# A change to a kernel

A Trainium2 kernel in raw Bass. Each change is traced through the code before it is run; then its result is given, and at the end why.

## The inputs

From the reference program:

~~~python
D_MODEL = 2048
BATCH = 1
SEQ = 256
DEPTH = 2
PLE_DIM = 256
D_FF = 4 * D_MODEL
NORM_EPS = 1e-6
ROPE_THETA = 500000.0
ROPE_FRACTION = 4
QBLK = 128
A_WIDTH = D_MODEL // 2
A_DV = 128
A_HEADS = A_WIDTH // A_DV
A_DC = A_DV // 2
A_IN = 3 * A_WIDTH
DIFF_SUBLN_EPS = 1e-5
B_WIDTH = D_MODEL // 2
B_HEAD = 64
B_HEADS = B_WIDTH // B_HEAD
DECAY_LORA = max(32, int(round(1.8 * D_MODEL ** 0.5 / 32)) * 32)
AAA_LORA = max(32, int(round(1.8 * D_MODEL ** 0.5 / 32)) * 32)
GATE_LORA = max(32, int(round(0.6 * D_MODEL ** 0.8 / 32)) * 32)
B_IN = 3 * B_WIDTH + DECAY_LORA + AAA_LORA + GATE_LORA
LNX_EPS = 64e-5
AB_IN = A_IN + B_IN
C_HEADS = 16
C_HEAD_DIM = D_MODEL // C_HEADS
C_KV_HEADS = 4
C_REP = C_HEADS // C_KV_HEADS
C_WIDTH = C_HEADS * C_HEAD_DIM
IDX_HEADS = 16
IDX_DIM = 64
TOPK_MAX = 256
LN_EPS = 1e-6
C_IN = C_WIDTH + 2 * C_KV_HEADS * C_HEAD_DIM + IDX_HEADS * IDX_DIM + IDX_DIM + IDX_HEADS
kernel_name = 'hybrid_diffattn_rwkv7_dsa_block'
~~~

The reference program's inputs, by name, type and shape:

~~~text
x: float32 [1, 256, 2048]
p: float32 [2, 1, 256, 256]
positions: int32 [1, 256]
mix_pre_g: float32 [2, 2048]
mix_post_g: float32 [2, 2048]
mlp_pre_g: float32 [2, 2048]
mlp_post_g: float32 [2, 2048]
w_mlp_up: float32 [2, 2048, 8192]
w_mlp_down: float32 [2, 8192, 2048]
w_ple_proj: float32 [2, 256, 2048]
w_ple_gate: float32 [2, 2048, 2048]
ple_post_g: float32 [2, 2048]
ab_w_in: float32 [1, 2048, 6592]
ab_w_out: float32 [1, 2048, 2048]
diff_lq1: float32 [1, 64]
diff_lk1: float32 [1, 64]
diff_lq2: float32 [1, 64]
diff_lk2: float32 [1, 64]
diff_subln_g: float32 [1, 128]
rwkv_mu: float32 [1, 3520]
rwkv_w0: float32 [1, 1024]
rwkv_w2: float32 [1, 96, 1024]
rwkv_a0: float32 [1, 1024]
rwkv_a2: float32 [1, 96, 1024]
rwkv_g2: float32 [1, 256, 1024]
rwkv_k_k: float32 [1, 1024]
rwkv_k_a: float32 [1, 1024]
rwkv_r_k: float32 [1, 16, 64]
rwkv_lnx_g: float32 [1, 1024]
rwkv_lnx_b: float32 [1, 1024]
c_w_in: float32 [1, 2048, 4176]
c_w_out: float32 [1, 2048, 2048]
idx_k_g: float32 [1, 64]
idx_k_b: float32 [1, 64]
~~~

## The kernel

This version passes the check below. Parts that the changes do not touch are left out, as marked.

~~~python
from contextlib import ExitStack, contextmanager
import math
import numpy as np
import concourse.bass as bass
from concourse import mybir
F32 = mybir.dt.float32
F32R = mybir.dt.float32r
BF16 = mybir.dt.bfloat16
I32 = mybir.dt.int32
ALU = mybir.AluOpType
ACT = mybir.ActivationFunctionType
AX = mybir.AxisListType
P = 128
T = 256
TT = T // P
D = 2048
# ... lines 17 to 36 left out
W = 512
# ... lines 38 to 42 left out
    for st in plan:
# ... lines 44 to 51 left out
        self.eng, self.sem, self.n, self.extra = eng, sem, 0, 0
# ... lines 53 to 63 left out
def build(nc, A, plan=FULL):
# ... lines 65 to 67 left out
    def sem(name):
        if name not in sems:
            sems[name] = ctx.enter_context(nc.semaphore(name))
        return sems[name]
# ... lines 72 to 100 left out
    st2 = at("st2", [P, 8], F32, 119.6875)
    rstd_m = at("rstd_m", [P, TT], F32, 119.71875)
    rstd_h = at("rstd_h", [P, TT], F32, 119.75)
    lam = at("lam", [P, 4], F32, 119.78125)
    first_half = at("first_half", [P, 6], F32, 119.8125)
    m = at("m", [P, TT, D], F32, 120)
    gpost = at("gpost", [P, D], F32, 136)
    hid = at("hid", [P, 2, TT, W], F32, 144)
    hTh = at("hTh", [P, KT, T], F32R, 152)
    hTl = at("hTl", [P, KT, T], F32R, 168)
    wple = at("wple", [P, 2, D], F32, 184)
    pT = at("pT", [P, 2, T], F32, 200)
    pin = at("pin", [P, TT, PLE], F32, 202)
    gate = at("gate", [P, TT, W], F32, 144)
    za = at("za", [P, TT, A_IN], F32, 120)
    zb = at("zb", [P, TT, B_IN], F32, 144)
    zprev = at("zprev", [P, 2, TT, W], F32, 171.5)
    mu = at("mu", [P, 2, W], F32, 179.5)
    qkT = at("qkT", [P, 2, T], F32, 183.5)
    sm = at("sm", [P, 2, 3 * P], F32, 185.5)
    pe_ = at("pe_", [P, 2, 3 * P], F32, 188.5)
    at_ = at("at_", [P, 3 * P], F32, 191.5)
    atT = at("atT", [P, 3, P], F32, 193)
    cau3 = at("cau3", [P, 3 * P], F32, 194.5)
    rt = at("rt", [P, 4, 64], F32, 196)
    lqk = at("lqk", [P, 4, A_DC], F32, 197)
    mx = at("mx", [P, 4, 4], F32, 198)
    subg = at("subg", [P, A_DV], F32, 118.5)
    r16 = at("r16", [P, 16], F32, 118.4375)
    asq = at("asq", [P, TT, AW], F32, 64)
    posi = at("posi", [P, TT], I32, 144)
    posf = at("posf", [P, TT], F32, 144.125)
    freq = at("freq", [P, 24], F32, 144.25)
    angle = at("angle", [P, 96], F32, 144.5)
    lw = at("lw", [P, TT, BW], F32, 183.5)
    av = at("av", [P, TT, BW], F32, 191.5)
    gv = [at(f"gv{tt}", [P, BW], F32, (179.5, 199.5)[tt]) for tt in range(TT)]
    kkv = at("kkv", [P, TT, BW], F32, 171.5)
    kk0 = za[:, :, AW:3 * AW].rearrange("p t (f c) -> p t f c", f=2)[:, :, :, 0:W]
    p_kk = at("p_kk", [P, BW], F32, 199.5)
    kk_sq = at("kk_sq", [P, BW], F32, 199.5)
    w2 = at("w2", [P, BW], F32, 48)
    a2 = at("a2", [P, BW], F32, 52)
    g2 = at("g2", [P, 2, BW], F32, 56)
    p_ka = at("p_ka", [P, BW], F32, 72)
    p_rk = at("p_rk", [P, BW], F32, 76)
    lnx_g = at("lnx_g", [P, BW], F32, 48)
    lnx_b = at("lnx_b", [P, BW], F32, 52)
    rkr = at("rkr", [P, TT, BW], F32, 56)
    loraT = at("loraT", [P, 4, T], F32, 203.5)
    ex1 = at("ex1", [P, TT, BW], F32, 80)
    ex2 = at("ex2", [P, TT, BW], F32, 88)
    bon = at("bon", [P, TT, B_HEADS], F32, 118)
    nrm = at("nrm", [P, TT, B_HEADS], F32, 118.125)
    WL = at("WL", [P, 8, 4], F32, 118.25)
    XT = [[at(f"{n}T{tt}", [P, 8, P], F32, (80 + 4 * i, (124, 128, 136, 140)[i])[tt])
           for i, n in enumerate(("A", "B", "K", "R"))] for tt in range(TT)]
    tmp_set = [[at(f"{n}{s}", [P, 4, P], F32, 96 + 2 * i + 8 * s) for i, n in
                enumerate(("MT", "Ti", "Y1"))] for s in range(2)]
    NT = at("NT", [P, 16, P], F32, 16)
    PT = at("PT", [P, 16, P], F32, 24)
    QT = at("QT", [P, 16, P], F32, 32)
    TTi = at("TTi", [P, 16, P], F32, 40)
    Xs = at("Xs", [P, BW], F32, 183.5)
    Us = at("Us", [P, BW], F32, 187.5)
    ST = at("ST", [P, 8, P], F32, 203.5)
    GAIN = {"ab_in": 0, "c_in": 1, "mlp0": 2, "mlp1": 3}
    def w_chunks(w, Q):
        v = w.rearrange("(Q q k p) n -> Q q p k n", q=4, k=4, p=P)
        return [v[Q, q] for q in range(4)]
    order = []
    for st_ in plan:
        order += {"ab": ["ab_in", "ab_out"], "c": ["c_in", "c_out"]}.get(st_, [st_])
    width = lambda st: C_W if st == "c_in" else W
    nxt = {a: (order[i + 1] if i + 1 < len(order) else None) for i, a in enumerate(order)}
    prv = {a: (order[i - 1] if i else None) for i, a in enumerate(order)}
    read_out = {"ab_in": ("ev_ab_in", 1, 12), "ab_out": ("m_out", 1, 3), "c_in": ("ev_c_in", 1, 8),
                "c_out": ("m_out", 1, 3), "mlp0": ("ev_dn", 1, 15), "mlp1": ("ev_dn", 1, 15),
                "ple0": ("ev_ple", 1, 3), "ple1": ("ev_ple", 1, 3)}
    updates = lambda st: st != order[0] and not st.endswith("_out")
# ... lines 181 to 187 stand in the diff
    for kind in ("xT", "xT_hi", "xT_lo"):
        counts[kind] = lambda st: 8
    for kind in ("sq_done", "hT", "hT_hi", "hT_lo", "ev_up", "ev_dn"):
        counts[kind] = lambda st: 16 if st.startswith("mlp") else 0
    for kind, n_ in (("gated", 4), ("emb", 4), ("ev_ple", 4), ("ple_in", 32), ("pT_mm", 1), ("pT", 1)):
        counts[kind] = lambda st, n_=n_: n_ if st.startswith("ple") else 0
    def mark(kind, st, v):
        before = order[:order.index(st)] if st in order else order
        return sem(kind), sum(counts[kind](a) for a in before) + v
    landed = [sem(f"landed{q}") for q in range(4)]
    hi_ready, lo_ready = sem("hi_ready"), sem("lo_ready")
    mm_used = sem("mm_used")
    def load_slab(sp, s, w, col, n, first=False):
        for q in range(4):
            if not first:
                sp.wait_ge(lo_ready, 4 * s - 3 + q)
            sp.dma_start(raw[:, q, :, 0:n], w[q][:, :, bass.ds(col, n)]).then_inc(landed[q], 16)
    def split_hi(act, s, q, n=W, fresh=False):
        act.wait_ge(landed[q], 16 * (s + 1))
        if not fresh:
            act.wait_ge(mm_used, 4 * s + q - 1)
        act.activation(whi[:, q % 2, :, 0:n], raw[:, q, :, 0:n], ACT.Copy).then_inc(hi_ready, 1)
    def split_lo(dve, s, q, n=W):
        dve.wait_ge(hi_ready, 4 * s + q + 1)
        dve.tensor_tensor(wlo[:, q % 2, :, 0:n], raw[:, q, :, 0:n], whi[:, q % 2, :, 0:n].bitcast(F32),
                          ALU.subtract).then_inc(lo_ready, 1)
    def mm_slab(pe, s, par_, n=W, free=None, before=None, lhs=(uTh, uTl)):
        if free:
            pe.wait_ge(*free)
        for q in range(4):
            if before:
                before(q)
            pe.wait_ge(lo_ready, 4 * s + q + 1)
            for k in range(4):
                for tt in range(TT):
                    o = bank[2 * par_ + tt][:, 0:n]
                    xh = lhs[0][:, 4 * q + k, tt * P:(tt + 1) * P]
                    xl = lhs[1][:, 4 * q + k, tt * P:(tt + 1) * P]
                    hi, lo = whi[:, q % 2, k, 0:n], wlo[:, q % 2, k, 0:n]
                    pe.matmul(o, xh, hi, start=(q == 0 and k == 0), stop=False)
                    pe.matmul(o, xh, lo, start=False, stop=False)
                    last = pe.matmul(o, xl, hi, start=False, stop=(q == 3 and k == 3))
            last.then_inc(mm_used, 1)
    def T_pe(pe, st, src, ready, b):
        for pr in range(2):
            g = 2 * b + pr
            if g >= 4:
                pe.wait_ge(*mark("xT_lo", st, g - 3))
            if g == 3 and st == order[0]:
                pe.wait_ge(sem("gpre_ready"), 1)
            if g == 3 and st.startswith("ple"):
                pe.wait_ge(*mark("pT", st, 1))
            for kk in range(2):
                for tt in range(TT):
                    if pr == 0 and kk == 0:
                        pe.wait_ge(*ready(tt, b))
                    c = (2 * pr + kk) * P
                    last = pe.transpose(bank[4 + g % 4][:, (2 * kk + tt) * P:(2 * kk + tt + 1) * P],
                                        src(tt, b)[:, c:c + P], ident[:])
            last.then_inc(sem("xT"), 1)
    def T_act(act, st, b, gain=None):
        for pr in range(2):
            g = 2 * b + pr
            act.wait_ge(*mark("xT", st, g + 1))
            for kk in range(2):
                k = 2 * g + kk
                sc = 1.0 if gain is None else gpre[:, gain, k:k + 1]
                last = act.activation(uTh[:, k, :], bank[4 + g % 4][:, kk * T:(kk + 1) * T], ACT.Copy, scale=sc)
            last.then_inc(sem("xT_hi"), 1)
    def T_dve(dve, st, b, gain=None):
        for pr in range(2):
            g = 2 * b + pr
            dve.wait_ge(*mark("xT_hi", st, g + 1))
            for kk in range(2):
                k = 2 * g + kk
                x = bank[4 + g % 4][:, kk * T:(kk + 1) * T]
                if gain is None:
                    last = dve.tensor_tensor(uTl[:, k, :], x, uTh[:, k, :].bitcast(F32), ALU.subtract)
                else:
                    last = dve.scalar_tensor_tensor(out=uTl[:, k, :], in0=x, scalar=gpre[:, gain, k:k + 1],
                                                    in1=uTh[:, k, :].bitcast(F32), op0=ALU.mult,
                                                    op1=ALU.subtract)
            last.then_inc(sem("xT_lo"), 1)
    def pe_first(pe, st, s, par_, src, ready, n=W, free=None):
        T_pe(pe, st, src, ready, 0)
        def before(q):
            for b in {0: (1,), 1: (), 2: (2, 3), 3: ()}[q] if st == "ab_out" else (q + 1,) if q < 3 else ():
                T_pe(pe, st, src, ready, b)
            pe.wait_ge(*mark("xT_lo", st, 2 * q + 2))
        mm_slab(pe, s, par_, n, free, before)
    def act_first(act, st, s, n, gain, squares=None):
        for b in range(4):
            if squares and st != order[0]:
                squares(b)
            T_act(act, st, b, gain)
            if b == 0 and st == order[0]:
                split_hi(act, s, 1, n, True)
            if squares and st == order[0]:
                squares(b)
            if b >= 2:
                split_hi(act, s, b, n)
    last_junk = [None]
    def square(act, x, total, signal, i, prev=None):
        prev = prev or last_junk[0]
        if prev:
            act.wait_ge(*prev)
        last_junk[0] = (signal, i)
        return act.activation(junk[:], x, ACT.Square, accum_out=total).then_inc(signal, 1)
    def h_src(tt, b):
        return h[:, tt, b * W:(b + 1) * W]
    def h_squares(act, st):
        def squares(b):
            for tt in range(TT):
# ... lines 301 to 309 stand in the diff
        link(dve.tensor_scalar(y.bitcast(I32), x.bitcast(I32), 1, None, ALU.logical_shift_right))
        link(dve.tensor_scalar(y.bitcast(I32), y.bitcast(I32), -1.0, float(0x5F3759DF), ALU.mult, ALU.add))
        for i in range(3):
            link(dve.tensor_tensor(t, y, y, ALU.mult))
            link(dve.scalar_tensor_tensor(out=t, in0=t, scalar=-0.5, in1=x, op0=ALU.mult, op1=ALU.mult))
            last = dve.scalar_tensor_tensor(out=y if i < 2 else x, in0=t, scalar=1.5, in1=y, op0=ALU.add,
                                            op1=ALU.mult)
            if i < 2:
                link(last)
        return last
    def rstd_from(dve, link, src, out_, n, eps):
        link(dve.tensor_reduce(out_, src, AX.X, ALU.add))
        link(dve.tensor_scalar(out_, out_, 1.0 / n, eps, ALU.mult, ALU.add))
        return rsqrt(dve, link, out_)
    def h_update(dve, link, st, prev, b):
        if b == 0:
# ... lines 326 to 356 stand in the diff
            h_update(dve, link, st, prev, 0)
            h_update(dve, link, st, prev, 1)
        T_dve(dve, st, 0, gain)
        split_lo(dve, s, 1, n)
        T_dve(dve, st, 1, gain)
        for b in (2, 3):
            T_dve(dve, st, b, gain)
            split_lo(dve, s, b, n)
        if gain is not None:
            dve.wait_ge(*mark("h_sq", st, 8))
            rstd_from(dve, link, hss[:], rstd_h[:], D, NORM_EPS).then_inc(sem("rstd"), 1)
    def prologue(fn, eng, st):
        if st == order[0]:
            fn(eng, base[st], 0, width(st), *((True,) if fn is split_hi else ()))
        elif prv[st].endswith("_in"):
            for q in range(2):
                fn(eng, base[st], q, width(st))
    def free_of(st, i):
        if i >= 2:
            return mark(read_out[st][0], st, read_out[st][1] * (i - 1))
        if prv[st] is None:
            return None
        name, by, v = read_out[prv[st]]
        return mark(name, prv[st], by * (v + i))
    N_CONSTS = 7
    HALF_A, HALF_C = A_DC // 8, C_HD // 8
    chain = sem("pool_chain")
    def pool_setup(pool):
        n = [0]
        def link(ins):
            ins.then_inc(chain, 1)
            n[0] += 1
            pool.wait_ge(chain, n[0])
        def keep(ap, pattern, cm, base_, op=ALU.is_ge, fill=0.0):
            return pool.affine_select(out=ap, in_=ap, compare_op=op, fill=fill, base=base_, pattern=pattern,
                                      channel_multiplier=cm)
        link(pool.memset(ident[:], 0.0))
        keep(ident[:], [[-1, P]], 1, 0, ALU.not_equal, 1.0).then_inc(sem("consts"), 1)
        link(pool.memset(m_su[:], 1.0))
        v = m_su[:].rearrange("p (j c) -> p j c", c=CH)
        link(keep(v, [[-CH, 2], [0, CH]], 1, 0))
        keep(v, [[CH, 2], [1, CH]], -1, -1).then_inc(sem("consts"), 1)
        link(pool.memset(m_ui[:], 1.0))
        v = m_ui[:].rearrange("p (j c) -> p j c", c=CH)
        link(keep(v, [[-CH, 2], [0, CH]], 1, 0))
        keep(v, [[CH, 2], [1, CH]], -1, 0).then_inc(sem("consts"), 1)
        link(pool.memset(m_l1[:], 0.0))
        v = m_l1[:].rearrange("p (j c) -> p j c", c=2)[:, :, 1:2]
        keep(v, [[-2, P // 2], [0, 1]], 1, 0, ALU.not_equal, 1.0).then_inc(sem("consts"), 1)
        link(pool.memset(m_lvt[:], 0.0))
        for i in range(6):
            b = 1 << i
            v = m_lvt[:, i, :].rearrange("p (j c) -> p j c", c=2 * b)[:, :, 0:b]
            link(pool.memset(v, 1.0))
            link(keep(v, [[-2 * b, P // (2 * b)], [0, b]], 1, -b))
            link(keep(v, [[2 * b, P // (2 * b)], [0, b]], -1, 2 * b - 1))
        pool.memset(st2[:, 6:7], 0.0).then_inc(sem("consts"), 1)
        link(pool.memset(causal[:], 0.0))
        keep(causal[:, P:T], [[-1, P]], 1, 0, ALU.is_ge, NEG).then_inc(sem("consts"), 1)
        pool.memset(st2[:, 7:8], 0.0).then_inc(sem("consts"), 1)
        for half, f0 in ((HALF_A, 0), (HALF_C, HALF_A)):
            for j in range(half):
                v = np.float32(THETA) ** (-(np.float32(j) * np.float32(2.0) / np.float32(2 * half)))
                pool.memset(freq[:, f0 + j:f0 + j + 1], float(np.float32(v))).then_inc(sem("freqs"), 1)
        with nc.allow_non_contiguous_dma(reason="256 positions"):
            pool.dma_start(posi[:], A["positions"][0].rearrange("(t p) -> p t", p=P)).then_inc(sem("pos_in"), 16)
    def act_setup(act):
        act.wait_ge(sem("gpre_T"), 1)
        act.activation(gpre[:], bank[7][:, 0:4 * KT], ACT.Copy).then_inc(sem("gpre_ready"), 1)
        act.wait_ge(sem("gpre_ready"), 1)
    def dve_setup(dve, link):
        dve.wait_ge(sem("gpre_ready"), 1)
    def step(fn, eng, s, st, nn, done, n=None, mid=None, skip=False, last=False):
        n = n or width(st)
        if not skip:
            fn(eng, s, 2, n)
            fn(eng, s, 3, n)
        if mid:
            mid()
        if nn:
# ... lines 437 to 443 left out
    def next_width(st):
        return width(nxt[st]) if nxt[st] and not st.endswith("_in") else None
# ... lines 446 to 465 left out
    def mlp_pe(pe, l, Q):
        st = f"mlp{l}"
# ... lines 468 to 472 left out
        if first:
            pe_first(pe, st, s, par_(0), h_src, h_ready(st), W, free_of(st, 0))
# ... lines 475 to 490 left out
    def mlp_act(act, l, Q):
        st = f"mlp{l}"
        first = isinstance(Q, int) and Q == 0
        final = isinstance(Q, int) and Q == 3
        for r in range(8):
# ... lines 496 to 506 left out
            def squares():
                act.wait_ge(*mark("ev_dn", f"mlp{l}", 4 * Q + j + 1))
                for tt in range(TT):
                    square(act, m[:, tt, j * W:(j + 1) * W], ssq[:, tt, j:j + 1], *mark("m_sq", st, 2 * j + tt + 1))
# ... lines 511 to 515 left out
        st = f"mlp{l}"
# ... lines 517 to 534 left out
    def ple_pe(pe, l):
        st = f"ple{l}"
# ... lines 537 to 544 left out
        for j in range(4):
            s = base[st] + j
            if j == 0:
                pe_first(pe, st, s, s % 2, h_src, h_ready(st), W, free_of(st, 0))
# ... lines 549 to 556 left out
    def ple_act(act, l):
        st = f"ple{l}"
# ... lines 559 to 561 left out
        for j in range(4):
            s = base[st] + j
            def sigmoid():
# ... lines 565 to 569 left out
                for tt in range(TT):
                    square(act, m[:, tt, j * W:(j + 1) * W], ssq[:, tt, j:j + 1], *mark("m_sq", st, 2 * j + tt + 1))
            step(split_hi, act, s, st, W if j < 3 else next_width(st), sigmoid, skip=(j == 0), last=(j == 3))
    def ple_dve(dve, link, l):
        st = f"ple{l}"
# ... lines 575 to 585 left out
    def out_act(act, st):
# ... lines 587 to 589 left out
        for j in range(4):
            s = base[st] + j
            def keep():
# ... lines 593 to 595 left out
                for tt in range(TT):
                    square(act, bank[2 * (s % 2) + tt][:], ssq[:, tt, j:j + 1], *mark("m_sq", st, 2 * j + tt + 1))
                for tt in range(TT):
                    last = act.activation(m[:, tt, j * W:(j + 1) * W], bank[2 * (s % 2) + tt][:], ACT.Copy)
                last.then_inc(sem("m_out"), 1)
# ... lines 601 to 621 left out
    def tr_pe(pe, name, groups, banks, first_waits=()):
        for w in first_waits:
            pe.wait_ge(*w)
        for g, items in enumerate(groups):
            if g >= len(banks):
                o = g - len(banks)
                pe.wait_ge(sem(f"{name}_out{o % 2}"), o // 2 + 1)
            for i, x in enumerate(items):
# ... lines 630 to 632 left out
    def tr_out(eng, name, outs, banks, me):
        for g, (o, rows, c0, c1) in enumerate(outs):
            if g % 2 == me:
# ... lines 636 to 638 left out
                ins.then_inc(sem(f"{name}_out{me}"), 1)
    def tr_all(eng, name, n):
        for me in range(2):
            if (n + 1 - me) // 2:
                eng.wait_ge(sem(f"{name}_out{me}"), (n + 1 - me) // 2)
# ... lines 644 to 652 left out
        for tt in range(TT):
# ... lines 654 to 665 left out
        link(dve.scalar_tensor_tensor(out=kq, in0=ang, scalar=-1.0, in1=ang, op0=ALU.mult, op1=ALU.max))
# ... lines 667 to 686 left out
    def ab_in_pe(pe):
        st, b = "ab_in", base["ab_in"]
        ev = sem("ev_ab_in")
        for i, (_, _, n) in enumerate(ab_slabs):
            if i == 0:
                pe_first(pe, st, b, b % 2, h_src, h_ready(st), W, free_of(st, 0))
# ... lines 693 to 708 left out
    def ab_in_act(act):
        st, b = "ab_in", base["ab_in"]
        prologue(split_hi, act, st)
        act_first(act, st, b, W, GAIN[st], h_squares(act, st))
        for i, (dst, col, n) in enumerate(ab_slabs):
# ... lines 714 to 750 left out
    def ab_in_pool(pool):
        for i, n in enumerate(("diff_lq1", "diff_lk1", "diff_lq2", "diff_lk2")):
# ... lines 753 to 758 left out
        for i, (_, col, n) in enumerate(ab_slabs[R0:]):
# ... lines 760 to 786 left out
        for tt in range(TT):
# ... lines 788 to 802 left out
        for tt in range(TT):
# ... lines 804 to 839 left out
    def ab_in_dve(dve, link):
        st, b = "ab_in", base["ab_in"]
        prologue(split_lo, dve, st)
        h_first(dve, link, st, b, W, GAIN[st], prv[st])
        for i, (_, _, n) in enumerate(ab_slabs):
# ... lines 845 to 907 left out
        for tt, cols, _ in PARTS3:
# ... lines 909 to 922 left out
        for tt, cols, _ in PARTS3:
# ... lines 924 to 930 left out
        for tt, cols, _ in PARTS3:
# ... lines 932 to 942 left out
        for tt, cols, _ in PARTS3:
# ... lines 944 to 964 left out
        for tt, _, n in PARTS3:
# ... lines 966 to 986 left out
        for tt in range(TT):
# ... lines 988 to 1016 left out
        for tt in range(TT):
# ... lines 1018 to 1022 left out
        for tt in range(TT):
# ... lines 1024 to 1061 left out
        for tt in range(TT):
# ... lines 1063 to 1114 left out
        for tt in range(TT):
# ... lines 1116 to 1123 left out
        for tt in range(TT):
# ... lines 1125 to 1240 left out
        for tt in range(TT):
# ... lines 1242 to 1245 left out
        for tt in range(TT):
# ... lines 1247 to 1261 left out
        link(dve.scalar_tensor_tensor(out=t1[:], in0=av[:], scalar=-1.0, in1=over_t(p_ka), op0=ALU.add, op1=ALU.mult))
        link(dve.scalar_tensor_tensor(out=kv, in0=t1[:], scalar=1.0, in1=kv, op0=ALU.add, op1=ALU.mult))
# ... lines 1264 to 1270 left out
        for tt in range(TT):
# ... lines 1272 to 1279 left out
        for tt in range(TT):
# ... lines 1281 to 1377 left out
    mb = at("mb", [P, TT, T], F32, 184)
# ... lines 1379 to 1397 left out
    def c_side_pe(pe, t):
        if t == T_QI:
            pe.wait_ge(sem("qi_roped"), 1)
            for g in range(4):
                for j, hp in enumerate((2 * g, 2 * g + 1)):
# ... lines 1403 to 1424 left out
        for n, (i, _, t_tr, b) in enumerate(qk_blocks):
# ... lines 1426 to 1439 left out
    def c_side_act(act, t):
# ... lines 1441 to 1457 left out
        for n, (i, _, t_tr, b) in enumerate(qk_blocks):
# ... lines 1459 to 1463 left out
    def c_side_dve(dve, link, t):
# ... lines 1465 to 1493 left out
        for n, (i, t_rope, _, _) in enumerate(qk_blocks):
# ... lines 1495 to 1520 left out
        if t - T_TOPK in range(4 * TT):
# ... lines 1522 to 1529 left out
            if part == 3:
                link(dve.tensor_scalar(mb[:, tt, 0:nk], sc, TAKEN / 2, NEG, ALU.is_gt, ALU.mult))
                link(dve.tensor_tensor(mb[:, tt, 0:nk], mb[:, tt, 0:nk], ca, ALU.add))
    def c_in_pe(pe):
        st, b = "c_in", base["c_in"]
        pe_first(pe, st, b, b % 2, h_src, h_ready(st), c_slabs[0][1], free_of(st, 0))
# ... lines 1536 to 1554 left out
        st, b = "c_in", base["c_in"]
# ... lines 1556 to 1568 left out
        st, b = "c_in", base["c_in"]
# ... lines 1570 to 1573 left out
    def c_pool(pool):
        pool.wait_ge(sem("ev_c_in"), 1)
        for i, n in enumerate(("idx_k_g", "idx_k_b")):
# ... lines 1577 to 1637 left out
    def c_dve(dve, link):
        c_side_dve(dve, link, 4 * N_C + 1)
        prologue(split_lo, dve, "c_out")
        for i in range(nu + 1):
            if i < nu:
                tt, hp = c_units[i]
                nk = (tt + 1) * P
                dve.wait_ge(sem("c_scores"), i + 1)
                if i >= 2:
                    dve.wait_ge(sem("c_exp"), 2 * (i - 1))
                x = psum[:, 1024 * (i % 2):1024 * (i % 2) + 1024].rearrange("p (c k) -> p c k", c=2)[:, :, 0:nk]
                y = smc[:, i % 2, :, 0:nk]
                dve.scalar_tensor_tensor(out=y, in0=x, scalar=C_HD ** -0.5,
                                         in1=mb[:, tt, 0:nk].unsqueeze(1).broadcast_to([P, 2, nk]), op0=ALU.mult,
                                         op1=ALU.add).then_inc(sem("c_masked"), 1)
                dve.wait_ge(sem("c_masked"), i + 1)
                link(dve.tensor_reduce(mxc[:, i % 2, 0:2], y, AX.X, ALU.max))
                dve.tensor_scalar(mxc[:, i % 2, 2:4], mxc[:, i % 2, 0:2], -1.0, None,
                                  ALU.mult).then_inc(sem("c_max"), 1)
            if i >= 1:
                u = i - 1
                tt, hp = c_units[u]
                dve.wait_ge(sem("c_exp"), 2 * u + 2)
                if u >= 4:
                    dve.wait_ge(sem("c_y"), u - 3)
                dve.reciprocal(rlc[:, u % 4, :], mxc[:, u % 2, 4:6]).then_inc(sem("c_rl"), 1)
                dve.wait_ge(sem("c_tr"), u + 1)
                if u >= 2:
                    dve.wait_ge(sem("c_pv"), u - 1)
                nq = 2 * (tt + 1)
                dve.tensor_copy(pcT[:, u % 2, 0:nq, :], bank[4 + u % 2][:, 0:nq * P]).then_inc(sem("c_wT"), 1)
    def y_src(st):
        y = za if st == "ab_out" else zc
        return lambda tt, b: (zb[:, tt, (b - 2) * W:(b - 1) * W] if st == "ab_out" and b >= 2 else
                              y[:, tt, b * W:(b + 1) * W])
    def y_ready(st):
        if st == "ab_out":
            return lambda tt, b: (sem("ya_done"), tt + 1) if b < 2 else (sem("yb_done"), tt + 1)
        return lambda tt, b: (sem("c_y"), nu)
    mats = {"ab_in": A["ab_w_in"][0], "ab_out": A["ab_w_out"][0], "c_in": A["c_w_in"][0], "c_out": A["c_w_out"][0]}
    end = order[-1]
    block = ctx.enter_context(nc.Block())
    @block.sync
    def _(sp):
        for i, g in enumerate((A["mix_pre_g"][0], A["mix_pre_g"][1], A["mlp_pre_g"][0], A["mlp_pre_g"][1])):
            sp.dma_start(g_rows[KT * i:KT * (i + 1), :], g.rearrange("(k p) -> k p", p=P)).then_inc(sem("gpre_in"), 16)
        for st in order:
            b = base[st]
            if st.startswith("mlp"):
                l = int(st[-1])
                up = A["w_mlp_up"][l]
                down = A["w_mlp_down"][l]
                def quarter(Q, first):
                    for j in range(4):
                        load_slab(sp, b + 8 * Q + j, w_chunks(up, 0), Q * 4 * W + j * W, W, first and j == 0)
                    for j in range(4):
                        load_slab(sp, b + 8 * Q + 4 + j, w_chunks(down, Q), j * W, W)
                quarter(0, b == 0)
                with sp.Fori(1, 4) as Q:
                    quarter(Q, False)
            elif st.startswith("ple"):
                for j in range(4):
                    load_slab(sp, b + j, w_chunks(A["w_ple_gate"][int(st[-1])], 0), j * W, W, b + j == 0)
            elif st == "ab_in":
                for i, c in enumerate(ab_cols):
                    if i == 0:
                        for q in range(4):
                            c4 = slice(q * W, (q + 1) * W)
                            sp.dma_start(h[:, :, c4], A["x"][0].rearrange("(t p) d -> p t d", p=P)[:, :, c4])\
                                .then_inc(sem(f"x_in{q}"), 16)
                            sp.dma_start(raw[:, q, :, :], w_chunks(mats[st], 0)[q][:, :, c:c + W])\
                                .then_inc(landed[q], 16)
                        continue
                    load_slab(sp, b + i, w_chunks(mats[st], 0), c, ab_slabs[i][2], b + i == 0)
            elif st == "c_in":
                w = w_chunks(mats[st], 0)
                for i, (col, n) in enumerate(c_slabs):
                    load_slab(sp, b + i, w, col, n, b + i == 0)
            else:
                if st == "ab_out":
# ... lines 1718 to 1724 stand in the diff
                .then_inc(sem("stored"), 16)
        sp.wait_ge(sem("stored"), 64)
    @block.gpsimd
    def _(pool):
        pool_setup(pool)
        for st in order:
            if st == "ab_in":
                ab_in_pool(pool)
                rwkv_pool(pool)
            if st.startswith("ple"):
                l = int(st[-1])
                if prv[st]:
                    pool.wait_ge(*mark("xT_lo", prv[st], 8))
                pool.dma_start(wple[:], A["w_ple_proj"][l].rearrange("(k p) n -> p k n", p=P))\
                    .then_inc(sem("ple_in"), 16)
                pool.dma_start(pin[:], A["p"][l, 0].rearrange("(t p) n -> p t n", p=P))\
                    .then_inc(sem("ple_in"), 16)
            if updates(st) and prv[st]:
                h_update_pool(pool, st, prv[st])
            if st == "c_in":
                c_pool(pool)
            if not st.endswith("_in"):
                g = {"ab_out": A["mix_post_g"][0], "c_out": A["mix_post_g"][1], "mlp0": A["mlp_post_g"][0],
                     "mlp1": A["mlp_post_g"][1], "ple0": A["ple_post_g"][0], "ple1": A["ple_post_g"][1]}[st]
                pool.wait_ge(*mark("xT_lo", st, 8))
                pool.dma_start(gpost[:], g.partition_broadcast(P)).then_inc(sem("gpost"), 16)
        h_update_pool(pool, "end", end)
    @block.scalar
    def _(act):
        act_setup(act)
        for st in order:
            if st.startswith("mlp"):
                l = int(st[-1])
                prologue(split_hi, act, st)
                act_first(act, st, base[st], W, GAIN[st], h_squares(act, st))
                mlp_act(act, l, 0)
                with act.Fori(1, 3) as Q:
                    mlp_act(act, l, Q)
                mlp_act(act, l, 3)
            elif st.startswith("ple"):
                prologue(split_hi, act, st)
                ple_act(act, int(st[-1]))
            elif st == "ab_in":
                ab_in_act(act)
                rwkv_act(act)
            elif st == "c_in":
                c_in_act(act)
                c_act(act)
            else:
                out_act(act, st)
    @block.vector
    def _(dve):
        link = Link(dve, sem("dve_chain"))
        dve_setup(dve, link)
        for st in order:
            if st.startswith("mlp"):
                l = int(st[-1])
                prologue(split_lo, dve, st)
                h_first(dve, link, st, base[st], W, GAIN[st], prv[st])
                mlp_dve(dve, l, 0)
                with dve.Fori(1, 3) as Q:
                    mlp_dve(dve, l, Q)
                mlp_dve(dve, l, 3)
            elif st.startswith("ple"):
                prologue(split_lo, dve, st)
                ple_dve(dve, link, int(st[-1]))
            elif st == "ab_in":
                ab_in_dve(dve, link)
                rwkv_dve(dve, link)
            elif st == "c_in":
                c_in_dve(dve, link)
# ... lines 1796 to 1802 stand in the diff
        pe.wait_ge(sem("consts"), 1)
        pe.wait_ge(sem("gpre_in"), 64)
        pe.transpose(bank[7][:, 0:4 * KT], g_rows[:], ident[0:4 * KT, 0:4 * KT]).then_inc(sem("gpre_T"), 1)
        for st in order:
            if st.startswith("mlp"):
                l = int(st[-1])
                mlp_pe(pe, l, 0)
                with pe.Fori(1, 4) as Q:
                    mlp_pe(pe, l, Q)
            elif st.startswith("ple"):
                ple_pe(pe, int(st[-1]))
            elif st == "ab_in":
                ab_in_pe(pe)
                rwkv_pe(pe)
            elif st == "c_in":
                c_in_pe(pe)
                c_pe(pe)
            else:
                out_pe(pe, st, y_src(st), y_ready(st))
    ctx.close()
def kernel(**inputs):
    from concourse import bacc
    from concourse.bass_utils import run_bass_kernel_spmd
    nc = bacc.Bacc("TRN2", target_bir_lowering=False, num_devices=1)
    arrays, A = {}, {}
    for name, a in inputs.items():
        a = np.ascontiguousarray(a)
        arrays[f"in_{name}"] = a
        A[name] = nc.dram_tensor(f"in_{name}", a.shape, mybir.dt.from_np(a.dtype), kind="ExternalInput").ap()
    A["out"] = nc.dram_tensor("out_0", (1, T, D), F32, kind="ExternalOutput").ap()
    build(nc, A)
    r = run_bass_kernel_spmd(nc, [arrays], core_ids=[0])
    return r.results[0]["out_0"]
~~~

## The check

Each version is built for the chip and then run in the instruction-level simulator with its race detector on. The run must end, and the outputs must be finite and agree with the reference within bounds. A version can fail by a data race, a semaphore race, a deadlock, NaN or inf, wrong values, a read of memory that it has not written, or a refusal by the build. The simulator fills memory that was never written with NaN and refuses most reads of bytes that still belong to an earlier tile.

## Change 1, to the kernel above

~~~diff
--- before.py
+++ after.py
@@ -181,7 +181,7 @@
     counts = {"m_sq": lambda st: 0 if st.endswith("_in") else 8,
               "m_out": lambda st: 4 if st.endswith("_out") else 0,
               "h_ready": lambda st: 4 if updates(st) else 0, "h_late": lambda st: 4 if updates(st) else 0,
-              "m_late": lambda st: 8 if updates(st) else 0, "rstd_m": lambda st: 1 if updates(st) else 0,
+              "m_gained": lambda st: 8 if updates(st) else 0, "m_late": lambda st: 4 if updates(st) else 0, "rstd_m": lambda st: 1 if updates(st) else 0,
               "gpost": lambda st: 0 if st.endswith("_in") else 16,
               "ev_ab_in": lambda st: 0, "ev_c_in": lambda st: 0,
               "h_sq": lambda st: 8 if st in GAIN else 0, "rstd": lambda st: 1 if st in GAIN else 0}
@@ -301,9 +301,12 @@
                 act.wait_ge(*h_ready(st)(tt, b))
                 square(act, h_src(tt, b), hss[:, tt, b:b + 1], *mark("h_sq", st, 2 * b + tt + 1))
         return squares
+    def late(st):
+        return 3 if st == "end" else 2
     def h_ready(st):
         return lambda tt, b: ((sem(f"x_in{b}"), 16) if st == order[0] else
-                              mark("h_ready" if b < 2 else "h_late", st, 2 * (b % 2) + tt + 1))
+                              mark("h_ready", st, 2 * b + tt + 1) if b < late(st) else
+                              mark("h_late", st, 2 * (b - late(st)) + tt + 1))
     def rsqrt(dve, link, x):
         n = x.free_size()
         y, t = nwt[:, 0, 0:n], nwt[:, 1, 0:n]
@@ -326,31 +329,27 @@
             dve.wait_ge(*mark("m_sq", prev, 8))
             rstd_from(dve, link, ssq[:], rstd_m[:], D, NORM_EPS).then_inc(sem("rstd_m"), 1)
             dve.wait_ge(*mark("rstd_m", st, 1))
-            dve.wait_ge(*mark("gpost", prev, 16))
+        dve.wait_ge(*mark("m_gained", st, 2 * b + 2))
+        for tt in range(TT):
+            dve.scalar_tensor_tensor(out=h_src(tt, b), in0=m[:, tt, b * W:(b + 1) * W], scalar=rstd_m[:, tt:tt + 1],
+                                     in1=h_src(tt, b), op0=ALU.mult, op1=ALU.add).then_inc(sem("h_ready"), 1)
+    def h_update_pool(pool, st, prev):
+        pool.wait_ge(*mark("gpost", prev, 16))
+        for b in range(4):
+            pool.wait_ge(*mark("m_sq", prev, 2 * b + 2))
             if prev.endswith("_out"):
-                dve.wait_ge(*mark("m_out", prev, 2))
-        for tt in range(TT):
-            mb = m[:, tt, b * W:(b + 1) * W]
-            link(dve.scalar_tensor_tensor(out=mb, in0=mb, scalar=rstd_m[:, tt:tt + 1],
-                                          in1=gpost[:, b * W:(b + 1) * W], op0=ALU.mult, op1=ALU.mult))
-            dve.tensor_tensor(h_src(tt, b), h_src(tt, b), mb, ALU.add).then_inc(sem("h_ready"), 1)
-    def h_update_pool(pool, st, prev):
-        pool.wait_ge(*mark("m_sq", prev, 8))
-        pool.wait_ge(*mark("gpost", prev, 16))
-        if prev.endswith("_out"):
-            pool.wait_ge(*mark("m_out", prev, 4))
-        for b in (2, 3):
+                pool.wait_ge(*mark("m_out", prev, b + 1))
             for tt in range(TT):
                 mb = m[:, tt, b * W:(b + 1) * W]
-                pool.tensor_tensor(mb, mb, gpost[:, b * W:(b + 1) * W], ALU.mult).then_inc(sem("m_late"), 1)
-            if b == 2:
-                pool.wait_ge(*mark("rstd_m", st, 1))
+                pool.tensor_tensor(mb, mb, gpost[:, b * W:(b + 1) * W], ALU.mult).then_inc(sem("m_gained"), 1)
+        pool.wait_ge(*mark("rstd_m", st, 1))
+        for b in range(late(st), 4):
             for tt in range(TT):
-                mb = m[:, tt, b * W:(b + 1) * W]
-                pool.wait_ge(*mark("m_late", st, 4 * (b - 2) + 1 + tt))
+                mb, i = m[:, tt, b * W:(b + 1) * W], 2 * (b - late(st)) + tt + 1
+                pool.wait_ge(*mark("m_gained", st, 2 * b + tt + 1))
                 pool.tensor_tensor(mb, mb, rstd_m[:, tt:tt + 1].broadcast_to([P, W]),
                                    ALU.mult).then_inc(sem("m_late"), 1)
-                pool.wait_ge(*mark("m_late", st, 4 * (b - 2) + 3 + tt))
+                pool.wait_ge(*mark("m_late", st, i))
                 pool.tensor_tensor(h_src(tt, b), h_src(tt, b), mb, ALU.add).then_inc(sem("h_late"), 1)
     def h_first(dve, link, st, s, n, gain, prev):
         if prev:
@@ -1718,7 +1717,7 @@
                     sp.wait_ge(sem("gated_y"), 8)
                 for j in range(4):
                     load_slab(sp, b + j, w_chunks(mats[st], 0), j * W, W)
-        for i, b in enumerate((0, 2, 1, 3)):
+        for b in range(4):
             sp.wait_ge(*h_ready("end")(1, b))
             c4 = slice(b * W, (b + 1) * W)
             sp.dma_start(A["out"][0].rearrange("(t p) d -> p t d", p=P)[:, :, c4], h[:, :, c4])\
@@ -1796,7 +1795,7 @@
                 c_dve(dve, link)
             else:
                 out_dve(dve, link, st)
-        for b in range(2):
+        for b in range(late("end")):
             h_update(dve, link, "end", end, b)
     @block.tensor
     def _(pe):
~~~

### Trace

1. The hunks, in order.
- Counts table: new kind `m_gained` with 8 per updating stage; `m_late` drops from 8 to 4.
- `late(st)` is new (3 for "end", else 2). `h_ready` now picks `h_ready` or `h_late` by `b < late(st)`.
- `h_update` (DVE): the gpost and m_out waits go, a wait on `m_gained` comes, and a multiply plus an add per tt become one `scalar_tensor_tensor` from `m`, `rstd_m` and `h` into `h`.
- `h_update_pool`: multiplies all four blocks of `m` by `gpost`, each after its own `m_sq`/`m_out`; then scales and adds blocks `late(st)`..3.
- Sync store: block order 0, 1, 2, 3 instead of 0, 2, 1, 3.
- Vector tail: `range(late("end"))`, three blocks instead of two.

2. Do the counts match the increments? For a normal stage pool issues 4 blocks × 2 tt = 8 `m_gained`, matching 8. The late loop runs b = 2, 3, giving 4 `m_late` (i = 1, 2, 3, 4) and 4 `h_late`. DVE runs b = 0, 1, giving 4 `h_ready`. All equal the table. For "end", DVE gives 6 `h_ready` and pool 2 `m_late` and 2 `h_late`. The table has no "end" entry, but `mark` takes `before = order` when `st` is not in it, and no stage follows "end". The offsets hold.

3. Does each waiter name the right value? Normal stage: b = 0 gives h_ready 1, 2; b = 1 gives 3, 4; b = 2 gives h_late 1, 2; b = 3 gives 3, 4. "end": b = 2 gives h_ready 5, 6; b = 3 gives h_late 2·(3−3)+tt+1 = 1, 2. The store waits for tt = 1: h_ready 2, 4, 6, then h_late 2. Each is the last increment of its block, and `stored` still reaches 64. `late` is defined in `build` before any call.

4. Can pool write a block of `m` while its square or its producer still uses it? This is the new overlap: the wait was `mark("m_sq", prev, 8)` and is now `2 * b + 2`. The mlp square is `square(act, m[:, tt, j * W:(j + 1) * W], ..., *mark("m_sq", st, 2 * j + tt + 1))`, incrementing once per tt. Block 0 is released at 2, block 2 at 6, block 3 at 8, so both tt of the block have been read. `square` begins with a wait on the preceding square, so the order of increments is also the order of completion. The mlp square itself follows `ev_dn` for that column block in the last quarter, so the accumulation that it reads is final. While pool scales block 0, later slabs write columns from 512 up, which are disjoint. The evacuation lines of mlp_dve and ple_dve are left out, but the square reads the finished value in both.

5. The `_out` stages differ: the square reads `bank`, and `m` is written afterwards by two Copy activations, with `last.then_inc(sem("m_out"), 1)` on the second. Is m_sq alone too early there? It would be, but `pool.wait_ge(*mark("m_out", prev, b + 1))` stands beside it, with one m_out per j: 1 for block 0, 4 for block 3. The increment sits on the tt = 1 copy; tt = 0 precedes it on ScalarE, whose queue the Trainium skill's PSUM page calls strict FIFO, with updates attached to engine instructions firing at completion.

6. Is `gpost` loaded before pool reads it, and kept until pool is done? `pool.wait_ge(*mark("gpost", prev, 16))` stands first. The next load follows a wait for `xT_lo` 8 of a later stage; that needs all h blocks, hence every `m_gained` multiply. DVE no longer reads gpost, so its removed wait had nothing else to protect. `gpost` at 136 to 144 KiB and `m` at 120 to 136 do not overlap each other, nor `hid`/`gate` at 144. In ab_out `za` covers 120 to 144, but the gpost load waits for `xT_lo` 8, after every transpose has read it.

7. Does DVE see finished data? `dve.wait_ge(*mark("m_gained", st, 2 * b + 2))`: 2 for block 0, 4 for block 1, 6 for block 2 at "end". The GPSIMD page warns that consecutive Pool instructions are not a barrier between cores, but a semaphore fires only after all eight finish, so the wait is sound. The removed m_out wait is covered through pool. `rstd_m` is awaited at b = 0, and later blocks follow on the same engine. The in-place product and sum has one writer and the same access pattern for input and output. The operands are all FP32 in SBUF, start at partition 0, and the scalar is a [P, 1] pointer: legal, and no quadrant mismatch arises.

8. Pool's late part: block 2, tt 0 waits m_gained 5 before rereading its own product; block 3, tt 1 waits 8. Then m_late i = 1..4 before the add. Each dependent pair has its wait. Is the old value of h still being read? `rstd_m` comes after DVE's wait for m_sq 8, which follows prev's matmuls and thus its transposes of h. Where prev has a gain, DVE also waited for h_sq 8.

9. At "end" block 2 of h changes writer from pool to DVE. Is it ordered after pool's earlier `h_late` write? The last updating stage's transposes wait on h_late, and their results reach DVE through xT, xT_hi and m_sq. That path also covers the PE read. Closed.

10. Can anything cycle? DVE computes rstd_m before it waits on m_gained. Pool issues all eight gains before waiting on rstd_m, and those gains need only m_sq, m_out and gpost. The gpost DMA waits on xT_lo of prev, which does not depend on this update. At "end" pool enters after its loop, with the same order. No cycle.

11. Reuse of `m` and `rstd_m` in the next stage: their readers finish before h_ready/h_late, and the next stage's transposes wait for those, so its writes come after. The `scalar_tensor_tensor` computes m·gpost·rstd + h; only rounding order changes.

12. Nothing printed fails. The riskiest new access is pool's in-place gain of block b while the producing stage still runs; `pool.wait_ge(*mark("m_sq", prev, 2 * b + 2))` with the `m_out` wait closes it. Left-out lines that touch `m` leave a small doubt. The forecast is a pass.

Verdict before the run: it passes the check (chance of passing: 89 in 100).

### Result

The version passed the check.

## Why change 1 passed

A near version deadlocked:

~~~text
DeadlockException: Deadlock detected!
simulate(): machine quiescent with 5 timeline(s) still parked — deadlock:
  The program has branches, so an instruction said to be still to come may never run.
  Core 0: SP is stuck at I-1183 (DMACopy, kernel.py:1723): h_ready (Sem114) is 24 and must be >= 26. Everything found on this core that adds to it has run; DVE I-7046 (TensorScalarPtr, kernel.py:334) is the last in program order.
  Core 0: PE is stuck at I-16761 (EventSemaphore, just after kernel.py:553): barrier_Pool_Activation_PE_DVE_SP_release (Sem97) is 0 and must be >= 1. PL I-16768 (EventSemaphore) would add 4, but comes 1 instruction after I-16767, where PL is stuck.
[cut]
~~~

From that version to this one:

~~~diff
--- before.py
+++ after.py
@@ -1796,5 +1796,5 @@
             else:
                 out_dve(dve, link, st)
-        for b in range(2):
+        for b in range(late("end")):
             h_update(dve, link, "end", end, b)
     @block.tensor
~~~

The easiest break is the end update, where ownership of h block 2 moves from Pool to Vector and three places must agree. `late("end")` returns 3, so `h_update_pool` starts its scale-and-add at `range(late(st), 4)`, block 3 only. `h_ready("end")` sends blocks 0 to 2 to the `h_ready` semaphore, and Vector must run `for b in range(late("end")):`. That gives 3 blocks × 2 tt = 6 increments, matching the store's wait `2 * b + tt + 1` = 6 at b = 2, tt = 1.

The near version kept `range(2)` there: 4 end increments. Its message shows SP at the output DMACopy with `h_ready` at 24 and 26 needed, and every adder found already run. The gap of 2 is block 2's two missing increments; 26 − 6 = 20 is the base from earlier stages, five updating stages at 4 each. Nobody would have updated block 2, and no later increment could come. The rule is from the code: the increments must reach the count waited for.

The early gain of `m` is kept safe by `mark("m_sq", prev, 2 * b + 2)` with `mark("m_out", prev, b + 1)`. In `h_update`, Vector reads `m` only after `mark("m_gained", st, 2 * b + 2)`.

The trace in hindsight. The forecast was right. Steps 2 and 3 decided it: 6 end increments from DVE, 2 from Pool, waits 2, 4, 6 and then `h_late` 2. Step 9 gave the ordering for the change of writer. Step 8 is false in one phrase: "prev's matmuls and thus its transposes of h" does not hold when prev is an `_out` stage, where `out_pe(pe, st, y_src(st), y_ready(st))` transposes y; h was transposed in the `_in` stage before. The conclusion stands. Step 4 rested partly on left-out lines of `mlp_dve` and `ple_dve`; the pass settles for the simulator the doubt about left-out accesses to `m` in step 12. Step 12 named the early gain as riskiest; the near run broke at the end loop instead. Chip: not run.

To carry over. When a block of work moves between engines by a stage-dependent bound, recount for the last use that the producing loop, the other engine's loop and the waiter's semaphore all use that same bound.
